# A change to a kernel

A Trainium2 kernel in raw Bass. Each change is traced through the code before it is run; then its result is given, and at the end why.

## The inputs

From the reference program:

~~~python
D_MODEL = 1024
BATCH = 1
SEQ = 256
DEPTH = 1
D_MIX = D_MODEL
D_CONV = D_MIX // 2
CONV_GROUPS = 8
D_GLA = D_MIX - D_CONV
GLA_HEADS = 4
HEAD_V = D_GLA // GLA_HEADS
HEAD_K = HEAD_V // 2
D_GLA_K = GLA_HEADS * HEAD_K
GATE_RANK = 16
GATE_NORMALIZER = 16.0
CHUNK = 64
D_FF = 2816
CONV_WIDTH = 3
EPS = 1e-6
SPLIT_SIZES = (D_CONV, D_CONV, D_CONV,
               D_GLA_K, D_GLA_K, D_GLA, D_GLA,
               GATE_RANK, GATE_RANK)
D_IN = sum(SPLIT_SIZES)
QBLK = 128
P_DIM = 256
MLA_HEADS = 8
Q_LORA = 256
KV_LORA = 128
NOPE_D = 64
ROPE_D = 32
V_D = 64
ROPE_THETA = 10000.0
ML_HEADS = 4
ML_HD = 128
ML_W = ML_HEADS * ML_HD
CONV_K = 4
MIX_W = MLA_HEADS * V_D + ML_W
IN_W = Q_LORA + KV_LORA + ROPE_D + ML_W + ML_W + ML_HEADS + ML_HEADS
N_GROUPS = 4
EXPERTS_PER_GROUP = 8
N_EXPERTS = N_GROUPS * EXPERTS_PER_GROUP
TOP_K = 2
D_EXPERT = 256
MOE_BLK = 128
_drawn_inputs = setup_inputs
def setup_inputs(seed=0):
    out = dict(first_inputs(seed))
    for name, value in second_inputs(seed + 1).items():
        if name != "x":
            out[name + "_2"] = value
    return out
def setup_inputs(seed=0):
    import zlib
    import numpy as np
    out = dict(_drawn_inputs(seed))
    spreads = {}
    factors = {'gate_bias_fwd': 2.871,
     'gate_bias_bwd': 2.804,
     'q_norm_g_2': 8.0,
     'kv_norm_g_2': 7.984,
     'conv_b_2': 3.882,
     'b_igate_2': 64.0,
     'mh_norm_g_2': 13.791,
     'ml_skip_2': 24.863,
     'b_router_group_2': 64.0,
     'b_router_expert_2': 42.057,
     'norm_ple_g_2': 64.0,
     'norm_ffn_g_2': 6.189}
    for name, (base, spread) in spreads.items():
        noise = np.random.default_rng([zlib.crc32(name.encode()), seed]).standard_normal(out[name].shape)
        drawn = base * np.exp(spread * noise) if base else spread * noise
        out[name] = jnp.asarray(drawn.astype(out[name].dtype))
    for name, factor in factors.items():
        out[name] = (out[name] * factor).astype(out[name].dtype)
    return out
~~~

## The kernel

This version passes the check below. Parts that the changes do not touch are left out, as marked.

~~~python
from contextlib import ExitStack
import numpy as np
import concourse.bass as bass
from concourse import mybir
F32 = mybir.dt.float32
F32R = mybir.dt.float32r
BF16 = mybir.dt.bfloat16
I32 = mybir.dt.int32
ALU = mybir.AluOpType
ACT = mybir.ActivationFunctionType
AX = mybir.AxisListType.X
P = 128
SEQ = 256
TB = SEQ // P
D = 1024
KD = D // P
EPS = 1e-6
NEG = -1e30
HEADS = 4
CH = 64
# ... lines 21 to 26 left out
A_HEADS = 8
# ... lines 28 to 32 left out
M_HEADS = 4
# ... lines 34 to 42 left out
UNIT = 4096
SLOTS = 6
RING = SLOTS + 6
PLE_AT = 42
NITEM = NCHUNK + 3
ROWS = (("norm_mix_pre", 8), ("norm_ffn_pre", 8), ("conv_a", 12), ("gate_bias_fwd", 2), ("gate_bias_bwd", 2),
        ("gla_head_norm", 1), ("norm_mix_g_2", 8), ("q_norm_g_2", 2), ("kv_norm_g_2", 1), ("conv_w_2", 16),
        ("conv_b_2", 4), ("mh_norm_g_2", 4), ("ml_skip_2", 4), ("norm_ffn_g_2", 8), ("norm_ple_g_2", 8))
def build(nc, a, out):
    with ExitStack() as ctx:
        sems = {}
        STEPS = {
            "pe_mix1": (("par_done", 1), ("turned_par", 1), ("lr_done", 1), ("q_done", 1), ("pre_done", 2), ("k_done", 1), ("v_done", 2), ("gc_done", 2),
                        ("scores_done", 4), ("kot_done", 2), ("gv_done", 2), ("kv_done", 3), ("gb_done", 2),
# ... lines 57 to 63 stand in the diff
                         ("exp_ready", 4), ("gc_ready", 2), ("kot_ready", 2), ("gb_ready", 2),
# ... lines 65 to 79 stand in the diff
            "pool_low": (("const2", 5), ("last_low", 1)),
            "landed_late": (("xm_landed", 16), ("last_landed", 16)),
# ... lines 82 to 86 left out
        for group, steps in STEPS.items():
            base = 0
# ... lines 89 to 91 left out
        def at(name, n):
            return n + shared[name][1] if name in shared else n
        def sig(name):
            name = shared[name][0] if name in shared else name
            if name not in sems:
                sems[name] = ctx.enter_context(nc.semaphore(name))
            return sems[name]
        def sb(name, shape, dt=F32):
            return ctx.enter_context(nc.sbuf_tensor(name, shape, dt))
        ps = ctx.enter_context(nc.psum_tensor("ps", [P, 8, 512], F32))
        x_tok = sb("x_tok", [P, TB, D])
        hh_at = -(-nc.sbuf_base // 32) * 32
        hh = sb("hh", [P, 2 * TB * D])
        hn = hh[:, 0:TB * D].rearrange("p (b d) -> p b d", b=TB)
        hT = hh[:, TB * D:2 * TB * D].rearrange("p (k t) -> p k t", k=KD)
        W_at = -(-nc.sbuf_base // 32) * 32
        W = sb("W", [P, SLOTS * UNIT])
# ... lines 109 to 114 left out
        ident = sb("ident", [P, P])
# ... lines 116 to 127 left out
        NAR = 19072 - (arena_at // 4 + 19072) % 8
        arena = sb("arena", [P, NAR])
# ... lines 130 to 132 left out
        def rounded(name, base, word, n):
            return nc.alloc_sbuf_tensor_at(name, [P, n], F32R, offset=base + 4 * word).ap()
# ... lines 135 to 139 left out
        off = [0]
        def take(n):
            o = off[0]
            off[0] += n
            assert off[0] <= NAR, off
            return arena[:, o:o + n]
        def v3(t, a_):
            return t.rearrange("p (a b) -> p a b", a=a_)
# ... lines 148 to 183 left out
        off[0] = 0
# ... lines 185 to 204 left out
        FRONT = NAR - 4 * UNIT
        assert off[0] <= FRONT
        off[0] = FRONT
# ... lines 208 to 213 left out
        w_up_parts = rounded("w_up_parts", arena_at, KEEP, 8192).rearrange("p (c part k n) -> p c part k n", c=4, part=2, k=KD)
        w_up_hl = [w_up_parts[:, :, part] for part in range(2)]
        uact_hl = [v4(t, 2, 2) for t in split_pair("uact", arena_at, KEEP + 8192, 1024)]
        hT_hl = [v3(t, KD) for t in split_pair("hT", W_at, 0, 2048)]
        w_dn_hl = [v3(t, 2) for t in split_pair("w_down", W_at, UNIT, 2048)]
        last_dn = [[t[:, 2 * i].rearrange("p k n -> p (k n)") for i in range(2)] for t in w_up_hl]
# ... lines 220 to 226 stand in the diff
        trig = v3(region[:, 256:384], TB)
        krt = v3(region[:, 384:512], TB)
# ... lines 229 to 233 left out
        wexp = v3(region, 4)
        kTa = v3(take(2048), A_HEADS)
        assert off[0] <= KEEP + UNIT
        off[0] = KEEP + UNIT
        cT = v3(take(768), 3)
        xmT = v3(take(4 * 259), 4)
# ... lines 240 to 242 left out
        off[0] = KEEP + 2 * UNIT
        szT = v3(take(1024), 4)
        xcT = v3(take(1024), 4)
        mqT = v3(take(1024), 4)
        hmt = v3(take(1024), 2)
        assert off[0] <= NAR
        off[0] = FRONT
        qTa = v3(take(2048), A_HEADS)
        v2 = v4(take(TB * A_HEADS * (VD + 1)), TB, A_HEADS)
        gat = v3(take(3 * 256), 3)
        assert off[0] <= KEEP
# ... lines 254 to 266 stand in the diff
        hden = small[:, 16:18]
        mmv = v3(small[:, 18:34], 8)
        mstd = small[:, 34:42]
        off[0] = ROUTE
# ... lines 271 to 300 left out
        HOMES = [spare[:]] + [W[:, s * UNIT:(s + 1) * UNIT] for s in (2, 3)]
        HOMES += [arena[:, FRONT + s * UNIT:FRONT + (s + 1) * UNIT] for s in range(3)]
        HOMES += [W[:, 0:UNIT], arena[:, FRONT + 3 * UNIT:FRONT + 4 * UNIT]]
        HOMES += [W[:, s * UNIT:(s + 1) * UNIT] for s in (1, 4, 5)]
        HOMES += [hh[:]]
        assert len(HOMES) == RING
# ... lines 307 to 313 stand in the diff
            return n - (n > PLE_AT)
        PW_ITEM = PLE_AT - 2
        pw = v3(ring(PW_ITEM)[:, 0:2048], 2)
        sgate = v3(ring(PLE_AT - 1)[:, 0:2048], 2)
        assert ring(NCHUNK) is HOMES[0] and ring(NCHUNK - 1) is HOMES[RING - 1]
# ... lines 319 to 322 left out
        def par_c(name, i, n=1):
            c = col[name] + i
            return par[:, c:c + n]
# ... lines 326 to 332 left out
        HIGH = (1, 4)
        PANEL_DONE = (("k_done", 1), ("v_done", 2), ("gc_done", 2), ("gv_done", 2), ("gb_done", 2), ("go_done", 2), ("y_done", 2))
        dense_low = [rounded(f"dense_low{s}", W_at, s * UNIT, UNIT) for s in RAW]
        dense_high = [rounded(f"dense_high{s}", W_at, s * UNIT, UNIT) for s in HIGH]
# ... lines 337 to 344 left out
        WO_PARTS = ((1, 0), (1, 1), (1, 2), (1, 3), (0, 0), (0, 1), (0, 2), (0, 3))
        def wo_part(h, q):
            return wo_high[q // 2][:, h, 2 * (q % 2):2 * (q % 2) + 2, :]
        PAN = [W[:, s * UNIT:(s + 1) * UNIT].rearrange("p (k n) -> p k n", k=KD) for s in range(SLOTS)]
# ... lines 349 to 358 left out
        wm = W[:, 3 * UNIT:3 * UNIT + 1536].rearrange("p (m h e) -> p m h e", m=3, h=M_HEADS)
# ... lines 360 to 366 left out
        OUT_PARTS = ((0, 0, 512, 5), (1, 0, 512, 7), (0, 512, 1024, 4), (1, 512, 768, 6), (1, 768, 1024, 0))
# ... lines 368 to 387 left out
        KV_AT = (((5, 0), (1, 0), (5, 256)), ((0, 0), (6, 0), (0, 256)))
# ... lines 389 to 392 left out
        def _(sp):
# ... lines 394 to 445 left out
            sp.dma_start(PAN[0], w_in2[:, :, C2_XM:C2_XM + 512]).then_inc(sig("xm_landed"), 16)
            sp.dma_start(PAN[1], w_in2[:, :, C2_Z:C2_Z + 512]).then_inc(sig("zw_landed"), 16)
            sp.dma_start(uq, a["w_uq_tok"]).then_inc(sig("uq_landed"), 16)
            sp.dma_start(ukv, a["w_ukv_2"][0]).then_inc(sig("uq_landed"), 16)
            sp.dma_start(wm[:, 0], a["w_mq_2"][0].rearrange("h d e -> d h e")).then_inc(sig("wm_landed"), 16)
            sp.dma_start(wm[:, 1], a["w_mk_2"][0].rearrange("h d e -> d h e")).then_inc(sig("wm_landed"), 16)
            sp.dma_start(wm[:, 2], a["w_mv_2"][0].rearrange("h d e -> d h e")).then_inc(sig("wm_landed"), 16)
            def load_chunk(n):
                g, j = divmod(chunk_of(n), CPG)
                sp.dma_start(ring(n), w_moe[g, j]).then_inc(sig(f"ring{n % RING}_landed"), 16)
            sp.wait_ge(sig("a2_used"), 1)
            sp.dma_start(PAN[5], w_o[:, :, 512:1024]).then_inc(sig("wo1_landed"), 16)
            sp.wait_ge(sig("zw_used"), 1)
            sp.dma_start(PAN[4], w_o[:, :, 0:512]).then_inc(sig("wo0_landed"), 16)
            def load_part(n, lo, hi):
                sp.dma_start(ring(n)[:, lo:hi], w_moe[0, n][:, lo:hi]).then_inc(sig(f"ring{n}_landed"), 16)
# ... lines 462 to 464 left out
            sp.wait_ge(sig("mv_done"), at("mv_done", 2))
            load_part(2, 0, 1536)
# ... lines 467 to 476 stand in the diff
            sp.wait_ge(sig("pv_done"), 4)
            load_part(3, 2048, 3088)
            sp.wait_ge(sig("y1_high"), 5)
            load_chunk(4)
            for n, (name, count) in enumerate((("half_used", 1), ("ym_ready", at("ym_ready", 2)), ("wo_used", 1), ("wo_used", 1),
# ... lines 482 to 485 left out
            for n in range(RING, NITEM):
# ... lines 487 to 493 left out
                if n == PLE_AT:
                    sp.dma_start(wple, a["w_ple_2"][0].rearrange("(k p) n -> p k n", p=P)).then_inc(sig(f"ring{n % RING}_landed"), 16)
                elif n < NCHUNK:
                    load_chunk(n)
                elif n == NCHUNK:
                    sp.dma_start(ring(n)[:, 0:UNIT // 2], w_moe[NGRP8 - 1, CPG - 1][:, 0:UNIT // 2]).then_inc(sig("last_landed"), 16)
                    sp.dma_start(ring(n)[:, UNIT // 2:UNIT], w_moe[NGRP8 - 1, CPG - 1][:, UNIT // 2:UNIT])\
                        .then_inc(sig(f"ring{n % RING}_landed"), 16)
# ... lines 502 to 515 left out
        def _(pool):
# ... lines 517 to 525 left out
            pool.affine_select(out=ident[:], in_=ident[:], compare_op=ALU.not_equal, fill=1.0, base=0,
                               pattern=[[-1, P]], channel_multiplier=1).then_inc(sig("ident_ready"), 1)
            pool.memset(rmask.rearrange("p (c t) -> p c t", t=CH)[:, :, 0:1], 0.0).then_inc(sig("rmask_ready"), 1)
            pool.affine_select(out=mask2[:, 0, :], in_=mask2[:, 0, :], compare_op=ALU.is_ge, fill=0.0, base=0,
                               pattern=[[1, P]], channel_multiplier=-1).then_inc(sig("mask_cut"), 1)
            pool.affine_select(out=mask2[:, 1, :], in_=mask2[:, 1, :], compare_op=ALU.is_ge, fill=0.0, base=0,
                               pattern=[[-1, P]], channel_multiplier=1).then_inc(sig("mask_cut"), 1)
            pool.wait_ge(sig("mask_cut"), 2)
            pool.affine_select(out=mask2[:, :, 0:CH], in_=mask2[:, :, 0:CH], compare_op=ALU.is_ge, fill=0.0,
                               base=CH - 1, pattern=[[0, 2], [0, CH]], channel_multiplier=-1).then_inc(sig("mask_cut"), 1)
            pool.affine_select(out=mask2[:, :, CH:P], in_=mask2[:, :, CH:P], compare_op=ALU.is_ge, fill=0.0,
                               base=-CH, pattern=[[0, 2], [0, CH]], channel_multiplier=1).then_inc(sig("mask_cut"), 1)
            pool.wait_ge(sig("dense_high"), 1)
            pool.tensor_tensor(piece(panel_hl(0)[1], 0, 0), piece(panel(0), 0, 0),
                               piece(panel_hl(0)[0], 0, 0).bitcast(F32), ALU.subtract).then_inc(sig("q_low"), 1)
# ... lines 541 to 555 left out
            pool.affine_select(out=sel4[0:4], in_=sel4[0:4], compare_op=ALU.not_equal, fill=-1.0, base=0,
                               pattern=[[-1, 4], [0, P]], channel_multiplier=1).then_inc(sig("const2"), 1)
            pool.wait_ge(sig("const2"), 1)
            pool.affine_select(out=cmask[:, 0:P], in_=cmask[:, 0:P], compare_op=ALU.is_ge, fill=NEG, base=0,
                               pattern=[[1, P]], channel_multiplier=-1).then_inc(sig("const2"), 1)
            pool.wait_ge(sig("const2"), 2)
            pool.affine_select(out=ustrict, in_=ustrict, compare_op=ALU.is_gt, fill=0.0, base=0,
                               pattern=[[1, P]], channel_multiplier=-1).then_inc(sig("const2"), 1)
            pool.wait_ge(sig("const2"), 3)
            pool.tensor_copy(counts[:, 0:P], ustrict).then_inc(sig("const2"), 1)
            pool.wait_ge(sig("const2"), 4)
# ... lines 567 to 586 stand in the diff
            pool.wait_ge(sig("mlp_done"), 1)
            pool.memset(xmT[:, :, 0:3], 0.0).then_inc(sig("edges_ready"), 1)
# ... lines 589 to 592 left out
            pool.wait_ge(sig("kr_ready"), at("kr_ready", 1))
            pool.tensor_copy(kTa[64:128, 1:A_HEADS, :], kTa[64:128, 0:1, :].broadcast_to([2 * ROPE, A_HEADS - 1, SEQ]))\
# ... lines 595 to 610 stand in the diff
            pool.wait_ge(sig("step_clear"), 1)
            pool.memset(SC.bitcast(F32), 0.0).then_inc(sig("step_clear"), 1)
# ... lines 613 to 624 left out
        def _(act):
            def link(ins, count=[0]):
                count[0] += 1
                ins.then_inc(sig("act_chain"), 1)
                act.wait_ge(sig("act_chain"), count[0])
            act.dma_start(prow[0:NROW, :], a["rows"]).then_inc(sig("rows_landed"), 16)
            act.dma_start(frow3, a["conv_ffn"][0].rearrange("t (r c) -> r t c", c=P)).then_inc(sig("frow_landed"), 16)
            def norm(r, halves=range(TB)):
                for b in halves:
# ... lines 634 to 641 left out
                    act.activation(stat[:, 4 * r + 2 + b:4 * r + 3 + b], stat[:, 4 * r + b:4 * r + b + 1], ACT.Sqrt,
                                   bias=epsc[:]).then_inc(sig("std_ready"), 1)
            def hand_over(r, b):
# ... lines 645 to 654 left out
                act.activation(stat[:, 42 + 4 * r + b:43 + 4 * r + b], stat[:, 40 + 4 * r + b:41 + 4 * r + b], ACT.Sqrt,
                               bias=stat[:, 61:62]).then_inc(sig("ystd_ready"), 1)
# ... lines 657 to 767 left out
            def conv_mlp(p, q, h, more=True):
# ... lines 769 to 774 left out
                for g, c in ((0, cgt[q]), (1, cvt[q])):
                    for i in range(2):
                        w = cwp[q][:, 6 * g + 3 * i + 1:6 * g + 3 * i + 2]
                        act.activation(c[:, i, :], ps[:, 2 * q + i, 256 * g:256 * g + 256], ACT.Copy,
                                       scale=w).then_inc(sig("centre_done"), 1)
# ... lines 780 to 823 left out
            def round_out(parts):
                for h, q in parts:
                    act.wait_ge(sig(f"wo{h}_landed"), 16)
                    if q >= 2:
                        act.wait_ge(sig("z2_late"), at("z2_late", 1))
                    act.copy(wo_part(h, q), PAN[4 + h][:, 2 * q:2 * q + 2, :]).then_inc(sig("dense_high"), 1)
# ... lines 830 to 842 left out
            for h in range(2):
                act.wait_ge(sig("xm_done"), at("xm_done", h + 1))
                for c in (2 * h, 2 * h + 1):
                    act.copy(proj_high[:, c], PAN[1][:, :, c * P:c * P + P]).then_inc(sig("dense_high"), 1)
                act.copy(xmT[:, 2 * h:2 * h + 2, 3:259], v3(ps[:, 6 + h, :], 2)).then_inc(sig("xm_ready"), 1)
            act.wait_ge(sig("cT_ready"), at("cT_ready", 2))
            act.copy(cT_hl[0], cT).then_inc(sig("ct_high"), 1)
            act.wait_ge(sig("uq_landed"), at("uq_landed", 32))
            for j in range(3):
                raw, high, _ = latent_piece(j)
                act.copy(high, raw).then_inc(sig("lat_high"), 1)
            round_out(WO_PARTS[0:2])
            for h in range(2):
                act.wait_ge(sig(("z2_done", "z2_late")[h]), at(("z2_done", "z2_late")[h], 1))
                act.activation(szT[:, 2 * h:2 * h + 2, :], v3(ps[:, 2 + h, :], 2), ACT.Silu).then_inc(sig("sz_ready"), 1)
            for n in range(2):
                conv, xc, qn = (("conv2_done", "xc_ready", "qn_ready"), ("conv2_late", "xc_late", "qn_late"))[n]
                for h in (2 * n, 2 * n + 1):
                    act.wait_ge(sig(conv), at(conv, h - 2 * n + 1))
                    act.activation(xcT[:, h, :], xcT[:, h, :], ACT.Silu, bias=par_c("conv_b_2", h)).then_inc(sig(xc), 1)
                for hp in (2 * n, 2 * n + 1):
                    if n == 0:
                        round_out(WO_PARTS[2 + hp:3 + hp])
                    act.wait_ge(sig("qa_done"), at("qa_done", hp + 1))
                    act.mul(qTa[0:64, 2 * hp:2 * hp + 2, :], v3(ps[0:64, hp, :], 2), A_SCALE).then_inc(sig(qn), 1)
            for hp in range(4):
                act.wait_ge(sig("ka_done"), at("ka_done", hp + 1))
                act.copy(kTa[0:64, 2 * hp:2 * hp + 2, :], v3(ps[0:64, 4 + hp, :], 2)).then_inc(sig("kn_ready"), 1)
# ... lines 871 to 902 stand in the diff
                act.copy(h1[0][:, 0:4, b * P:(b + 1) * P], v3(ps[:, b, :], 4)).then_inc(sig("y1_high"), 1)
                if b == 0:
                    act.wait_ge(sig("mvar_ready"), 1)
                    act.activation(mstd, mstd, ACT.Sqrt, bias=epsc[:]).then_inc(sig("mstd_ready"), 1)
            for b in range(TB):
                act.wait_ge(sig("ym_ready"), at("ym_ready", b + 1))
                act.copy(h1[0][:, 4:8, b * P:(b + 1) * P], hT[:, 4:8, b * P:(b + 1) * P]).then_inc(sig("y1_high"), 1)
            act.wait_ge(sig("pT_done"), at("pT_done", 1))
            act.copy(pT, v3(ps[:, 0, :], 2)).then_inc(sig("pT_ready"), 1)
            norm(3)
            act.wait_ge(sig("gsub_ready"), at("gsub_ready", 1))
            act.activation(g4[1], g4[1], ACT.Exp).then_inc(sig("rt_exp"), 1)
# ... lines 915 to 919 left out
            act.activation(sm[4], sm[4], ACT.Exp).then_inc(sig("rt_exp"), 1)
# ... lines 921 to 923 left out
            def act_step(n):
# ... lines 925 to 927 left out
                act.copy(aT, v3(ps[:, 3, 0:256], 2)).then_inc(sig("aT_ready"), 1)
# ... lines 929 to 955 left out
            def gated(n):
                b, lo, hi, bank = OUT_PARTS[n]
# ... lines 958 to 960 left out
            def squared(n):
                b, lo, hi, _ = OUT_PARTS[n]
# ... lines 963 to 1005 left out
        def _(dve):
            def link(ins, count=[0]):
                count[0] += 1
                ins.then_inc(sig("dve_chain"), 1)
                dve.wait_ge(sig("dve_chain"), count[0])
# ... lines 1011 to 1352 left out
            for j in range(3):
                raw, high, low = latent_piece(j)
                dve.wait_ge(sig("lat_high"), at("lat_high", j + 1))
                dve.tensor_tensor(low, raw, high.bitcast(F32), ALU.subtract).then_inc(sig("lat_low"), 1)
            def conv2(n):
                done = ("conv2_done", "conv2_late")[n]
                for h in (2 * n, 2 * n + 1):
                    dve.wait_ge(sig("xm_ready"), at("xm_ready", n + 1))
                    for tap in range(4):
# ... lines 1362 to 1367 left out
                        else:
                            dve.scalar_tensor_tensor(xcT[:, h, :], src, w, xcT[:, h, :], ALU.mult, ALU.add).then_inc(sig(done), 1)
# ... lines 1370 to 1379 left out
            dve.tensor_copy(ufl, ps[:, 6, 8:16]).then_inc(sig("ucol_ready"), 1)
            for h in range(M_HEADS):
                dve.wait_ge(sig(("negM_done", "negM_late")[h // 2]), at(("negM_done", "negM_late")[h // 2], 1))
                m = ps[:, (7, 4)[h // 2], 256 * (h % 2):256 * (h % 2) + 256]
                dve.scalar_tensor_tensor(wexp[:, h, 0:256], m, ucol[:, h:h + 1], cmask, ALU.add, ALU.add)\
                   .then_inc(sig("warg_half"), 1)
                dve.scalar_tensor_tensor(wexp[:, h, 256:384], m[:, 128:256], ucol[:, 4 + h:5 + h], cmask[:, 0:P],
                                         ALU.add, ALU.add).then_inc(sig("warg_ready"), 1)
            dve.wait_ge(sig("warg_half"), 4)
            dve.sem_inc(sig("warg_all"), 1)
# ... lines 1390 to 1407 stand in the diff
                if h == 0:
# ... lines 1409 to 1418 stand in the diff
            def moments(h):
# ... lines 1420 to 1423 left out
            def attended(n):
                b, hq, bank = PV[n]
                o = v3(ps[:, bank, 0:4 * (VD + 1)], 4)
                r = rsum[:, b, 4 * hq:4 * hq + 4]
                dve.wait_ge(sig("pv_done"), n + 1)
# ... lines 1429 to 1437 stand in the diff
                dve.tensor_tensor(h1[1][o], src, h1[0][o].bitcast(F32), ALU.subtract).then_inc(sig("y1_low"), 1)
            weigh(0)
            weigh(1)
# ... lines 1441 to 1451 stand in the diff
            lower_out(0, 0, 0, v3(ps[:, 0, :], 4))
            attended(3)
            moments(2)
            moments(3)
# ... lines 1456 to 1459 left out
            for b in range(TB):
                for h in range(M_HEADS):
                    v = hmt[:, b, h * P:(h + 1) * P]
                    dve.tensor_scalar(v, v, mmv[:, 2 * h + b, 0:1], mstd[:, 2 * h + b:2 * h + b + 1],
# ... lines 1464 to 1470 stand in the diff
                link(dve.tensor_tensor(y, v3(ps[:, 2 + b, :], 4), szT[:, :, b * P:(b + 1) * P], ALU.mult))
                if b == 1:
                    lower_out(2, 4, 0, hT[:, 4:8, 0:P])
                dve.tensor_tensor(y, y, xcT[:, :, b * P:(b + 1) * P], ALU.add).then_inc(sig("ym_ready"), 1)
            dve.wait_ge(sig("ym_ready"), at("ym_ready", 2))
            lower_out(3, 4, 1, hT[:, 4:8, P:SEQ])
# ... lines 1477 to 1546 left out
            def lower_slots(half, n):
                bank, name = ((3, "ypa_ready"), (2, "ypb_ready"))[half]
# ... lines 1549 to 1668 left out
        def _(pe):
# ... lines 1670 to 2000 left out
            for b in range(TB):
                product(ps[:, b, :], [t[:, 2, b * P:(b + 1) * P] for t in cT_hl],
                        [t.rearrange("p (h c) -> p h c", h=A_HEADS)[:, :, NOPE:P] for t in ukv_hl], True, True).then_inc(sig("v2_done"), 1)
# ... lines 2004 to 2006 left out
            def gate(m, banks, name, free):
                for n in range(2):
# ... lines 2009 to 2011 left out
                    for i in range(2):
                        h = 2 * n + i
                        last = pe.matmul(ps[:, banks[n], 256 * i:256 * i + 256], wm[:, m, h, :], xcT[:, h, :], start=True, stop=True)
                    last.then_inc(sig(name), 1)
# ... lines 2016 to 2039 stand in the diff
                    pe.wait_ge(sig("pm_ready"), h)
                pe.matmul(ps[:, 6, 0:256], mkT[:, h, 0:P], mqT[:, h, :], start=True, stop=True)
                pe.matmul(ps[:, 6, 256:384], mkT[:, h, P:SEQ], mqT[:, h, P:SEQ], start=True, stop=True).then_inc(sig("qk_done"), 1)
            def num(h):
                pe.wait_ge(sig("pm_ready"), h + 1)
                if h >= 1:
                    pe.wait_ge(sig("hm_ready"), h)
                else:
                    pe.wait_ge(sig("mv_ready"), at("mv_ready", 2))
                p_ = pm[h % 2]
                pe.matmul(ps[:, 2, 0:129], p_[:, 0:P], vext[:, 0, h, :], start=True, stop=True)
                pe.matmul(ps[:, 2, 129:258], p_[:, P:2 * P], vext[:, 0, h, :], start=True, stop=False)
# ... lines 2052 to 2071 stand in the diff
                if n == 0:
                    pe.wait_ge(sig("mv_ready"), at("mv_ready", 2))
                o = v3(ps[:, bank, 0:4 * (VD + 1)], 4)
                for kb in range(b + 1):
                    for hh in range(4):
                        h = 4 * hq + hh
                        e = EB[:, h, :] if kb else EA[:, h, b * P:(b + 1) * P]
# ... lines 2079 to 2105 stand in the diff
            def turn_o(b):
                pe.wait_ge(sig("o_ready"), 3 + b)
                for k in range(4):
                    last = pe.transpose(ps[:, b, k * P:(k + 1) * P], otok[:, b, k * P:(k + 1) * P], ident[:])
                last.then_inc(sig("oT_done"), 1)
            turn_o(0)
            attend(3)
# ... lines 2113 to 2170 left out
            def set_sum(b, half):
                if half == 0:
                    pe.wait_ge(sig("x_ready"), 4 + b + 1)
                return pe.matmul(ps[:, 4 + 2 * b + half, :], ident[:], x_tok[:, b, 512 * half:512 * half + 512], start=True, stop=False,
                                 skip_group_check=True)
# ... lines 2176 to 2390 left out
~~~

## The check

Each version is built for the chip and then run in the instruction-level simulator with its race detector on. The run must end, and the outputs must be finite and agree with the reference within bounds. A version can fail by a data race, a semaphore race, a deadlock, NaN or inf, wrong values, a read of memory that it has not written, or a refusal by the build. The simulator fills memory that was never written with NaN and refuses most reads of bytes that still belong to an earlier tile. The race detector takes semaphore waits and drains, with what follows from them, as order. Queue order serves between TensorE's matmuls and transposes, except in the row-tile case below; on another engine it does not order a compute instruction's write after an earlier compute instruction's read, whatever the distance. It also counts as data races, when nothing orders them, two engines on one PSUM bank and 32-partition quadrant, reads included; two matmuls from different row tiles of one tiling mode into one bank and quadrant; and two Pool instructions in which different Q7 cores both read or both write the same 16 partitions, the cores being counted from each operand's start partition. A wait on an engine's compute instruction covers its earlier compute instructions. Most reads of SBUF or PSUM bytes last written under another tensor's name are refused, padding included.

## Change 1, to the kernel above

~~~diff
--- before.py
+++ after.py
@@ -57,7 +57,7 @@
                         ("o_done", 2), ("go_done", 2), ("onT_done", 2), ("u_done", 3), ("u_turned", 1)),
             "pe_mix2": (("c_done", 2), ("xm_done", 2), ("cT_done", 2), ("turned_done", 1), ("z2_done", 1),
                         ("gT_done", 1), ("negM_done", 1), ("z2_late", 1), ("negM_late", 1), ("qa_done", 4), ("ka_done", 4), ("v2_done", 2),
-                        ("mq_done", 2), ("sa_done", 6), ("mk_done", 2), ("mv_done", 2), ("nt_done", 1)),
+                        ("mq_done", 2), ("sa_done", 3), ("mk_done", 2), ("sa_late", 3), ("mv_done", 2)),
             "pe_route": (("oT_done", 2), ("hmT_done", 2), ("pT_done", 1), ("y2_done", 2), ("logits_done", 2), ("rank_done", 1),
                          ("pw_done", 4), ("half_back", 1)),
             "act_mix1": (("lr_ready", 1), ("q_ready", 1), ("ln_ready", 1), ("k_ready", 1), ("v_ready", 2),
@@ -65,15 +65,15 @@
                          ("osq_ready", 1), ("ostd_ready", 1), ("sgo_ready", 2), ("uc_ready", 3)),
             "act_mix2": (("cs_ready", 1), ("cstd_ready", 1), ("gln_ready", 1), ("xm_ready", 2), ("ct_high", 1), ("lat_high", 3), ("sz_ready", 2),
                          ("xc_ready", 2), ("qn_ready", 2), ("xc_late", 2), ("qn_late", 2), ("kn_ready", 4), ("v2_ready", 2), ("mq_ready", 2),
-                         ("floor_ready", 1), ("wexp_ready", 4), ("mk_ready", 2), ("mv_ready", 2), ("nm_high", 2),
-                         ("skip_ready", 4), ("e_ready", 6), ("pT_ready", 1)),
+                         ("floor_ready", 1), ("raw_ready", 3), ("wexp_ready", 1), ("mk_ready", 2), ("raw_late", 3), ("wexp_late", 3),
+                         ("mv_ready", 2), ("e_ready", 6), ("pT_ready", 1)),
             "dve_mix1": (("params_out", 3), ("z_ready", 2), ("rest_half", 1), ("cum_ready", 1), ("qk_ready", 6), ("PT_ready", 4),
                          ("m_ready", 2), ("conv_a", 9), ("ya_ready", 1), ("oms_ready", 1), ("on_ready", 2),
                          ("yb_ready", 2)),
             "dve_mix2": (("gz_ready", 2), ("cn_ready", 4), ("gk_ready", 4), ("cT_ready", 2), ("kr_ready", 1), ("csq_ready", 1),
                          ("gi_ready", 1), ("gates_ready", 1), ("ct_low", 1), ("lat_low", 3), ("conv2_done", 2), ("ucol_ready", 1),
                          ("qr_ready", 2), ("conv2_late", 2), ("qr_late", 2),
-                         ("max_ready", 12), ("nmax_ready", 1), ("nm_ready", 1)),
+                         ("max_ready", 6)),
             "landed_root": (("q0_landed", 16), ("uq_landed", 32)),
             "landed_root2": (("q1_landed", 16), ("wm_landed", 48)),
             "pool_root": (("q_low", 1), ("krope_spread", 1)),
@@ -220,7 +220,8 @@
         assert KEEP + 8192 + 2048 <= NAR
         off[0] = KEEP
         csq = take(256)
-        nmax, nmaxh, rsum = (v3(take(16), TB) for _ in range(3))
+        nmax, rsum = (v3(take(16), TB) for _ in range(2))
+        off[0] += 16
         off[0] += 208
         region = take(1536)
         ang, turns, arg, sc = (v4(region[:, 64 * n:64 * n + 64], TB, 2) for n in range(4))
@@ -254,13 +255,17 @@
         EA = v3(hh[:, 0:TB * D], A_HEADS)
         EB = v3(gbc[:], A_HEADS)
         otok = v3(kTa.rearrange("p h t -> p (h t)")[:, 0:1024], TB)
-        selr = rounded("selr", W_at, 3 * UNIT + 1536, 1024)
-        nm = rounded("nm", W_at, 3 * UNIT + 2560, 256)
-        selw = W[:, 3 * UNIT + 3008:3 * UNIT + 4032]
-        mrow = nc.alloc_sbuf_tensor_at("mrow", [P, 384], BF16, offset=W_at + 4 * (3 * UNIT + 2816)).ap()
-        SA = ((0, 0, 4, 4), (0, 4, 4, 5), (1, 0, 2, 6), (1, 2, 2, 7), (1, 4, 2, 0), (1, 6, 2, 1))
+        mrow = nc.alloc_sbuf_tensor_at("mrow", [P, 384], BF16, offset=W_at + 4 * (3 * UNIT + 1536)).ap()
+        SA = ((0, 0, 4, 4), (1, 0, 2, 6), (1, 2, 2, 7), (0, 4, 4, 5), (1, 4, 2, 0), (1, 6, 2, 1))
         ST = ((0, 0, 2), (0, 2, 2), (1, 0, 4), (0, 4, 2), (0, 6, 2), (1, 4, 4))
-        PV = ((0, 0, 3), (1, 0, 4), (0, 1, 5), (1, 1, 7))
+        ST_BANK = (3, 7, 0, 1, 3, 7)
+        PV = ((0, 0, 4), (1, 0, 5), (0, 1, 0), (1, 1, 1))
+        raw_homes = [W[:, 3 * UNIT + 2048 + 512 * n:3 * UNIT + 2560 + 512 * n] for n in range(4)]
+        raw_homes += [arena[:, FRONT + 512 * n:FRONT + 512 * n + 512] for n in range(2)]
+        raw = [v3(t, heads) for t, (_, _, heads, _) in zip(raw_homes, SA)]
+        def raw_block(b, h, kb):
+            n, h0 = [(n, h0) for n, (b_, h0, heads, _) in enumerate(SA) if b_ == b and h0 <= h < h0 + heads][0]
+            return raw[n][:, h - h0, kb * P:(kb + 1) * P]
         pm = [junk[:, 384 * q:384 * q + 384] for q in range(2)]
         ucol = stat[:, 52:60]
         ufl = small[:, 0:8]
@@ -307,7 +312,7 @@
         def ring(n):
             return HOMES[n % RING]
         def landings(n):
-            return 16 * (n // RING + 1) + (0, 0, 32, 32, 0, 16, 0, 0, 0, 0, 0, 0)[n % RING]
+            return 16 * (n // RING + 1) + (0, 0, 16, 32, 0, 16, 0, 0, 0, 0, 0, 0)[n % RING]
         def item(chunk):
             return chunk + (chunk >= PLE_AT)
         def chunk_of(n):
@@ -467,10 +472,8 @@
             load_part(3, 3088, UNIT)
             sp.wait_ge(sig("conv2_late"), at("conv2_late", 2))
             load_part(5, 0, 1800)
-            sp.wait_ge(sig("sel_built"), 8)
-            load_part(2, 3008, UNIT)
             sp.wait_ge(sig("st_done"), 6)
-            load_part(2, 1536, 3008)
+            load_part(2, 1536, UNIT)
             load_part(3, 0, 2048)
             sp.wait_ge(sig("num_done"), 4)
             load_part(5, 1800, UNIT)
@@ -567,20 +570,9 @@
             pool.memset(counts[:, P:2 * P], 1.0).then_inc(sig("const2"), 1)
             pool.wait_ge(sig("const2"), 5)
             pool.wait_ge(sig("up_low"), (NPAIR - 1) * 4)
-            pool.memset(mrow[0:1, 0:CH], 0.0).then_inc(sig("sel_built"), 1)
-            pool.memset(mrow[0:1, CH:P], 1.0).then_inc(sig("sel_built"), 1)
-            pool.memset(mrow[0:1, P:3 * P], NEG).then_inc(sig("sel_built"), 1)
-            pool.memset(selw, 0.0).then_inc(sig("sel_built"), 1)
-            pool.wait_ge(sig("sel_built"), 4)
-            pool.tensor_copy(nm, selw[:, 0:256]).then_inc(sig("sel_built"), 1)
-            pool.wait_ge(sig("sel_built"), 5)
-            for n in range(2):
-                pool.affine_select(out=v3(selw[0:64 * n + 8], A_HEADS), in_=v3(selw[0:64 * n + 8], A_HEADS), compare_op=ALU.not_equal,
-                                   fill=1.0, base=-64 * n, pattern=[[-1, A_HEADS], [0, P]],
-                                   channel_multiplier=1).then_inc(sig("sel_built"), 1)
-                pool.wait_ge(sig("sel_built"), 6 + n)
-            pool.tensor_copy(selr, selw).then_inc(sig("sel_built"), 1)
-            pool.wait_ge(sig("sel_built"), 8)
+            pool.memset(mrow[0:1, 0:CH], 1.0).then_inc(sig("mask_built"), 1)
+            pool.memset(mrow[0:1, CH:P], 0.0).then_inc(sig("mask_built"), 1)
+            pool.memset(mrow[0:1, P:3 * P], NEG).then_inc(sig("mask_built"), 1)
             pool.wait_ge(sig("down_high"), 2 * (NPAIR - 1) + 1)
             pool.tensor_tensor(last_dn[1][0], DN[0][:, 0], last_dn[0][0].bitcast(F32), ALU.subtract).then_inc(sig("last_low"), 1)
             pool.wait_ge(sig("last_low"), at("last_low", 1))
@@ -595,16 +587,22 @@
                 .then_inc(sig("krope_spread"), 1)
             pool.wait_ge(sig("krope_spread"), at("krope_spread", 1))
             pool.wait_ge(sig("conv2_late"), at("conv2_late", 2))
-            for n, (h, q) in enumerate(WO_PARTS):
+            def lower_wo(n):
+                h, q = WO_PARTS[n]
                 o = (slice(None), slice(2 * q, 2 * q + 2))
                 pool.wait_ge(sig("dense_high"), 32 + 8 + n + 1)
                 pool.tensor_tensor(wo_low[h][o], PAN[4 + h][o], wo_part(h, q).bitcast(F32), ALU.subtract).then_inc(sig("dense_rest"), 1)
                 pool.wait_ge(sig("dense_rest"), 4 + n + 1)
-            pool.wait_ge(sig("skip_ready"), at("skip_ready", 4))
+            for n in range(6):
+                lower_wo(n)
+            pool.wait_ge(sig("mk_done"), at("mk_done", 2))
             pool.tensor_tensor(xcT[:], xcT[:], szT[:], ALU.mult).then_inc(sig("gates_folded"), 1)
             pool.wait_ge(sig("gates_folded"), 1)
-            pool.tensor_tensor(szT[:], szT[:], par_c("mh_norm_g_2", 0, 4).unsqueeze(2).broadcast_to([P, 4, SEQ]),
-                               ALU.mult).then_inc(sig("gates_folded"), 1)
+            for n, (t, name) in enumerate(((xcT, "ml_skip_2"), (szT, "mh_norm_g_2"))):
+                pool.tensor_tensor(t[:], t[:], par_c(name, 0, 4).unsqueeze(2).broadcast_to([P, 4, SEQ]), ALU.mult).then_inc(sig("gates_folded"), 1)
+            pool.wait_ge(sig("gates_folded"), 3)
+            lower_wo(6)
+            lower_wo(7)
             pool.wait_ge(sig("y2_done"), at("y2_done", 2))
             pool.wait_ge(sig("krope_spread"), at("krope_spread", 1))
             pool.memset(Yp.bitcast(F32), 0.0).then_inc(sig("step_clear"), 1)
@@ -871,32 +869,39 @@
             for b in range(TB):
                 act.wait_ge(sig("v2_done"), at("v2_done", b + 1))
                 act.copy(v2[:, b, :, 0:VD], v3(ps[:, b, :], A_HEADS)).then_inc(sig("v2_ready"), 1)
-            round_out(WO_PARTS[4:5])
             for h in range(2):
                 act.wait_ge(sig("mq_done"), at("mq_done", h + 1))
                 act.copy(mqT[:, 2 * h:2 * h + 2, :], v3(ps[:, 2 + h, :], 2)).then_inc(sig("mq_ready"), 1)
-            round_out(WO_PARTS[5:6])
             act.wait_ge(sig("ucol_ready"), at("ucol_ready", 1))
             act.activation(ufl, ufl, ACT.Exp, scale=-1.0).then_inc(sig("floor_ready"), 1)
-            for h in range(M_HEADS):
+            def exp_scores(n):
+                b, h, heads, bank = SA[n]
+                nk = P * (b + 1)
+                act.wait_ge(sig("max_ready"), at("max_ready", n + 1))
+                if n >= 4:
+                    act.wait_ge(sig("sa_late"), at("sa_late", 3))
+                for hh in range(heads):
+                    last = act.activation(raw[n][:, hh, :], ps[:, bank, nk * hh:nk * hh + nk], ACT.Exp, bias=nmax[:, b, h + hh:h + hh + 1])
+                last.then_inc(sig("raw_ready" if n < 3 else "raw_late"), 1)
+            def exp_gate(h):
                 act.wait_ge(sig("warg_ready"), h + 1)
-                act.activation(wexp[:, h, :], wexp[:, h, :], ACT.Exp).then_inc(sig("wexp_ready"), 1)
-            round_out(WO_PARTS[6:8])
+                act.activation(wexp[:, h, :], wexp[:, h, :], ACT.Exp).then_inc(sig("wexp_late" if h else "wexp_ready"), 1)
+            for n in range(3):
+                exp_scores(n)
+            exp_gate(0)
             for h in range(2):
                 act.wait_ge(sig("mk_done"), at("mk_done", h + 1))
                 act.mul(mkT[:, 2 * h:2 * h + 2, :], v3(ps[:, 2 + h, :], 2), float(P) ** -0.5).then_inc(sig("mk_ready"), 1)
+            for n in range(3, 6):
+                exp_scores(n)
+            for h in range(1, M_HEADS):
+                exp_gate(h)
             for b in range(TB):
                 act.wait_ge(sig("mv_done"), at("mv_done", b + 1))
                 act.copy(vext[:, b, :, 0:128], v3(ps[:, 4 + b, :], 4)).then_inc(sig("mv_ready"), 1)
-            act.wait_ge(sig("nt_done"), at("nt_done", 1))
-            act.wait_ge(sig("sel_built"), 5)
-            for r in (0, 64):
-                act.copy(nm[r:r + A_HEADS], ps[r:r + A_HEADS, 7, 0:256]).then_inc(sig("nm_high"), 1)
-            for h in range(M_HEADS):
-                act.activation(xcT[:, h, :], xcT[:, h, :], ACT.Copy, scale=par_c("ml_skip_2", h)).then_inc(sig("skip_ready"), 1)
             for n, (kb, h, heads) in enumerate(ST):
                 act.wait_ge(sig("st_done"), n + 1)
-                act.activation((EA, EB)[kb][:, h:h + heads, :], v3(ps[:, n % 2, :], heads), ACT.Exp).then_inc(sig("e_ready"), 1)
+                act.copy((EA, EB)[kb][:, h:h + heads, :], v3(ps[:, ST_BANK[n], :], heads)).then_inc(sig("e_ready"), 1)
             act.activation(small[:, 8:9], epsc[:], ACT.Sqrt).then_inc(sig("table_ready"), 1)
             for b in range(TB):
                 act.wait_ge(sig("oT_done"), at("oT_done", b + 1))
@@ -1390,18 +1395,21 @@
             turned_q(0)
             conv2(1)
             turned_q(1)
+            dve.wait_ge(sig("wo0_landed"), 16)
+            dve.wait_ge(sig("z2_late"), at("z2_late", 1))
+            dve.wait_ge(sig("dense_high"), 32 + 8 + 4)
+            for h, q in WO_PARTS[4:8]:
+                dve.tensor_copy(wo_part(h, q), PAN[4 + h][:, 2 * q:2 * q + 2, :]).then_inc(sig("dense_high"), 1)
             for n, (b, h, heads, bank) in enumerate(SA):
                 nk = P * (b + 1)
-                m = v3(ps[:, bank, 0:heads * nk], heads)
-                dve.wait_ge(sig("sa_done"), at("sa_done", n + 1))
-                dve.tensor_reduce(nmax[:, b, h:h + heads], m[:, :, 0:nk - CH], AX, ALU.max, negate=True).then_inc(sig("max_ready"), 1)
-                dve.tensor_reduce(nmaxh[CH:P, b, h:h + heads], m[CH:P, :, nk - CH:nk], AX, ALU.max, negate=True)\
+                done = ("sa_done", "sa_late")[n // 3]
+                dve.wait_ge(sig(done), at(done, n % 3 + 1))
+                dve.tensor_reduce(nmax[:, b, h:h + heads], v3(ps[:, bank, 0:heads * nk], heads), AX, ALU.max, negate=True)\
                    .then_inc(sig("max_ready"), 1)
-            dve.wait_ge(sig("max_ready"), at("max_ready", 2 * len(SA)))
-            dve.tensor_tensor(nmax[CH:P], nmax[CH:P], nmaxh[CH:P], ALU.min).then_inc(sig("nmax_ready"), 1)
             def weigh(h):
                 dve.wait_ge(sig("qk_done"), h + 1)
-                dve.wait_ge(sig("wexp_ready"), at("wexp_ready", h + 1))
+                done = "wexp_late" if h else "wexp_ready"
+                dve.wait_ge(sig(done), at(done, max(h, 1)))
                 dve.tensor_tensor(pm[h % 2], ps[:, 6, 0:384], wexp[:, h, :], ALU.mult).then_inc(sig("pm_ready"), 1)
             def divide(h):
                 dve.wait_ge(sig("num_done"), h + 1)
@@ -1409,10 +1417,8 @@
                     dve.wait_ge(sig("floor_ready"), at("floor_ready", 1))
                 nd = ps[:, 2, 0:258].rearrange("p (b e) -> p b e", b=2)
                 den = hden[:, 0:2]
-                link(dve.tensor_copy(den.unsqueeze(2), nd[:, :, 128:129]))
-                link(dve.scalar_tensor_tensor(den, den, -1.0, den, ALU.mult, ALU.max))
-                link(dve.tensor_tensor(den.unsqueeze(2), den.unsqueeze(2),
-                                       ufl.rearrange("p (b h) -> p b h", b=2)[:, :, h:h + 1], ALU.max))
+                link(dve.scalar_tensor_tensor(den.unsqueeze(2), nd[:, :, 128:129], 0.0,
+                                              ufl.rearrange("p (b h) -> p b h", b=2)[:, :, h:h + 1], ALU.abs_max, ALU.max))
                 link(dve.reciprocal(den, den))
                 dve.tensor_tensor(hmt.rearrange("p b (h e) -> p b h e", h=4)[:, :, h, :], nd[:, :, 0:128],
                                   den.unsqueeze(2).broadcast_to([P, 2, P]), ALU.mult).then_inc(sig("hm_ready"), 1)
@@ -1429,9 +1435,6 @@
                 link(dve.reciprocal(r.unsqueeze(2), o[:, :, VD:VD + 1]))
                 dve.tensor_tensor(v3(otok[:, b, 256 * hq:256 * hq + 256], 4), o[:, :, 0:VD],
                                   r.unsqueeze(2).broadcast_to([P, 4, VD]), ALU.mult).then_inc(sig("o_ready"), 1)
-            dve.wait_ge(sig("nm_high"), at("nm_high", 2))
-            dve.tensor_tensor(nm[64:64 + A_HEADS], ps[64:64 + A_HEADS, 7, 0:256], nm[64:64 + A_HEADS].bitcast(F32),
-                              ALU.subtract).then_inc(sig("nm_ready"), 1)
             def lower_out(n, k, b, src):
                 o = (slice(None), slice(k, k + 4), slice(b * P, b * P + P))
                 dve.wait_ge(sig("y1_high"), 3 + n + 1)
@@ -1441,11 +1444,11 @@
             divide(0)
             weigh(2)
             divide(1)
+            weigh(3)
             attended(0)
             attended(1)
             moments(0)
             moments(1)
-            weigh(3)
             divide(2)
             attended(2)
             divide(3)
@@ -1464,7 +1467,7 @@
                                       ALU.subtract, ALU.mult).then_inc(sig("hmn_ready"), 1)
                 if b == 0:
                     lower_out(1, 0, 1, v3(ps[:, 1, :], 4))
-            dve.wait_ge(sig("gates_folded"), 2)
+            dve.wait_ge(sig("gates_folded"), 3)
             for b in range(TB):
                 dve.wait_ge(sig("hmT_done"), at("hmT_done", b + 1))
                 y = hT[:, 4:8, b * P:(b + 1) * P]
@@ -2016,24 +2019,24 @@
             gate(0, (2, 3), "mq_done", ((("qn_late", 1), ("qr_late", 1)), (("qn_late", 2), ("qr_late", 2))))
             pe.wait_ge(sig("krope_spread"), at("krope_spread", 1))
             pe.wait_ge(sig("kn_ready"), at("kn_ready", 4))
-            for n, (b, h, heads, bank) in enumerate(SA):
+            def scores(n):
+                b, h, heads, bank = SA[n]
                 nk = P * (b + 1)
                 if n >= 4:
                     pe.wait_ge(sig("v2_ready"), at("v2_ready", n - 3))
                 for hh in range(heads):
-                    last = pe.matmul(ps[:, bank, nk * hh:nk * hh + nk], qTa[:, h + hh, b * P:(b + 1) * P], kTa[:, h + hh, 0:nk],
-                                     start=True, stop=True)
-                last.then_inc(sig("sa_done"), 1)
+                    pe.matmul(ps[:, bank, nk * hh:nk * hh + nk], qTa[:, h + hh, b * P:(b + 1) * P], kTa[:, h + hh, 0:nk],
+                              start=True, stop=False, skip_group_check=True)
+                pe.matmul(v3(ps[:, bank, 0:heads * nk], heads)[:, :, nk - CH:nk], mrow[0:1, 0:P], mrow[0:1, P:P + CH * heads],
+                          start=False, stop=True, skip_group_check=True).then_inc(sig(("sa_done", "sa_late")[n // 3]), 1)
+            pe.wait_ge(sig("mask_built"), 3)
+            for n in range(3):
+                scores(n)
             gate(1, (2, 3), "mk_done", ((("mq_ready", 1),), (("mq_ready", 2),)))
-            for b in range(TB):
-                pe.wait_ge(sig("max_ready"), at("max_ready", 2 * b + 2))
-                for h in range(M_HEADS):
-                    last = pe.matmul(ps[:, 4 + b, h * P:(h + 1) * P], xmT[:, h, 3 + b * P:3 + (b + 1) * P], wm[:, 2, h, :],
-                                     start=True, stop=True)
-                last.then_inc(sig("mv_done"), 1)
+            for n in range(3, 6):
+                scores(n)
             def qk(h):
                 if h == 0:
-                    pe.wait_ge(sig("max_ready"), at("max_ready", 6))
                     pe.wait_ge(sig("mq_ready"), at("mq_ready", 2))
                     pe.wait_ge(sig("mk_ready"), at("mk_ready", 2))
                 else:
@@ -2052,20 +2055,24 @@
                 pe.matmul(ps[:, 2, 129:258], p_[:, 2 * P:3 * P], vext[:, 1, h, :], start=False, stop=True).then_inc(sig("num_done"), 1)
             def turned_scores(n):
                 kb, h, heads = ST[n]
-                nq = 512 // heads
-                o = v3(ps[:, n % 2, :], heads)
+                o = v3(ps[:, ST_BANK[n], :], heads)
                 if n < 2:
-                    pe.wait_ge(sig("max_ready"), at("max_ready", 10 + 2 * n))
+                    pe.wait_ge(sig("mk_ready"), at("mk_ready", 2))
+                elif n < 4:
+                    pe.wait_ge(sig("raw_late"), at("raw_late", n))
                 else:
-                    pe.wait_ge(sig("e_ready"), at("e_ready", n - 1))
+                    pe.wait_ge(sig("e_ready"), at("e_ready", n - 3))
                 for hh in range(heads):
-                    pe.matmul(o[:, hh, :], v3(selr, A_HEADS)[0:72, h + hh, :], nm[0:72, kb * P:SEQ], start=(hh == 0), stop=False,
-                              skip_group_check=True)
-                pe.matmul(o[:, :, 0:CH], mrow[0:1, 0:P], mrow[0:1, P:P + CH * heads], start=False, stop=False, skip_group_check=True)
-                for hh in range(heads):
-                    last = pe.matmul(o[:, hh, :], kTa[:, h + hh, kb * P:(kb + 1) * P], qTa[:, h + hh, kb * P:SEQ], start=False, stop=True,
-                                     skip_group_check=True)
+                    for b in range(kb, TB):
+                        last = pe.transpose(o[:, hh, (b - kb) * P:(b - kb + 1) * P], raw_block(b, h + hh, kb), ident[:])
                 last.then_inc(sig("st_done"), 1)
+            def mix_values():
+                pe.wait_ge(sig("raw_late"), at("raw_late", 1))
+                for b in range(TB):
+                    for h in range(M_HEADS):
+                        last = pe.matmul(ps[:, 4 + b, h * P:(h + 1) * P], xmT[:, h, 3 + b * P:3 + (b + 1) * P], wm[:, 2, h, :],
+                                         start=True, stop=True)
+                    last.then_inc(sig("mv_done"), 1)
             def attend(n):
                 b, hq, bank = PV[n]
                 pe.wait_ge(sig("e_ready"), at("e_ready", 3 * hq + 2 + b))
@@ -2079,27 +2086,21 @@
                         last = pe.matmul(o[:, hh, :], e, v2[:, kb, h, :], start=(kb == 0 and hh == 0), stop=(kb == b),
                                          skip_group_check=True)
                 last.then_inc(sig("pv_done"), 1)
-            pe.wait_ge(sig("nmax_ready"), at("nmax_ready", 1))
-            for b in range(TB):
-                for r in (0, 64):
-                    last = pe.matmul(ps[r:r + A_HEADS, 7, b * P:(b + 1) * P], nmax[:, b, :], ident[:], start=True, stop=True)
-            last.then_inc(sig("nt_done"), 1)
-            qk(0)
-            pe.wait_ge(sig("nm_ready"), at("nm_ready", 1))
-            pe.wait_ge(sig("sel_built"), 8)
             turned_scores(0)
             turned_scores(1)
+            qk(0)
+            mix_values()
             qk(1)
+            turned_scores(2)
             num(0)
-            turned_scores(2)
             turned_scores(3)
             qk(2)
+            turned_scores(4)
             num(1)
+            turned_scores(5)
+            qk(3)
             attend(0)
             attend(1)
-            turned_scores(4)
-            turned_scores(5)
-            qk(3)
             num(2)
             attend(2)
             num(3)
~~~

### Trace

1. The hunks in the diff's order.
- STEPS: `sa_done` splits into `sa_done` 3 and `sa_late` 3. `nt_done`, `nm_high`, `skip_ready`, `nmax_ready` and `nm_ready` go, `raw_ready`, `raw_late` and `wexp_late` come, and `max_ready` becomes 6.
- `nmaxh` becomes 16 skipped words.
- `selr`, `nm`, `selw` go. `mrow` moves to slot 3 word 1536. `raw_homes` take slot 3 words 2048-4095 and arena FRONT words 0-1023. SA is reordered; ST_BANK and PV change banks.
- The extra entry in `landings` for ring 2 falls from 32 to 16.
- SP: ring 2 loads in two parts.
- Pool: only three memsets of `mrow`, with 1 and 0 swapped; the order of `lower_wo` and the gate folding changes.
- ACT: `exp_scores` and `exp_gate`; ST results are now copied, not exponentiated.
- DVE: four wo roundings, one max reduction per SA entry, a shorter `divide`, `weigh(3)` earlier, `gates_folded` 3.
- PE: scores get a mask matmul, `turned_scores` becomes transposes, `mix_values` moves.

2. Space and ring loads. `wm` ends at slot 3 word 1536. `mrow`, 384 bf16, is 192 words: 1536-1727. Raw 0-3 fill 2048-4095. SP loads 0-1536 after `mv_done` 2 and 1536-4096 after `st_done` 6. Two landings give 32 = 16 + 16, which matches `landings`. Raw 4 and 5 lie on `qTa` heads 0-3; `act.wait_ge(sig("sa_late"), at("sa_late", 3))` puts their writes after the last score matmul, and ring 3's words 0-2048 load after `st_done` 6.

3. Shared counts. PE order is mq 2, scores 0-2, mk 2, scores 3-5, mv 2, as STEPS lists them. ACT order is floor, raw 3, wexp 1, mk 2, raw 3, wexp 3, mv 2, e 6, pT. `max_ready` counts one per SA entry. These agree.

4. `dense_high`: ACT makes parts 0-3, reaching 44. DVE has `dve.wait_ge(sig("dense_high"), 32 + 8 + 4)` before adding four more. Could two engines mix their increments? After parts 0-3 no ACT increment of it is printed, so by the printed lines Pool's waits 45-48 are met by DVE alone.

5. Mask orientation. Queries are now on the PSUM partitions. `mrow[0:1, 0:CH]` = 1 gives NEG to queries 0-63 of a block in its last 64 key columns. For b = 1, nk = 256, columns 192-255. The earlier code reduced those columns only on partitions 64-127, so the intended mask is the same. Moving width is 64 × 4 = 256 for n = 0 and 128 for n = 1, within words 128-383 of `mrow`. The shapes fit, and the memsets precede through `mask_built` 3.

6. Does the mask matmul add to the scores? Run n = 0: b = 0, heads = 4, bank 4, nk = 128. The loop issues four matmuls with `start=True, stop=False, skip_group_check=True`, to columns 0-127, 128-255, 256-383 and 384-511. The Trainium skill's PSUM page states that a `first_mm` matmul clears the written bits of the whole 2 KiB bank on the quadrants written, not only its own columns. After head 0, bits 0-127 are set. Head 1's start clears them and sets 128-255. After head 3 only bits 384-511 are set; the data of heads 0-2 remain.
Then `mrow` × NEG is written with `start=False` to columns 64-127, 192-255, 320-383 and 448-511. By the same page, a clear bit means overwrite. Only head 3's columns 448-511 accumulate. For heads 0-2, partitions 0-63 get -1e30, as wanted, but partitions 64-127 get 0 × NEG = 0 in place of their scores.

7. The other trips. n = 1: b = 1, 2 heads, bank 6, columns 0-255 and 256-511. Head 1's start clears head 0's bits, so columns 192-255 of head 0 become 0 on partitions 64-127. Head 1 is right. n = 5, bank 1, heads 6 and 7: head 6 is damaged, head 7 right. Does `skip_group_check=True` prevent this? It names a check and changes no start flag. The former `turned_scores` had `start=(hh == 0)`, and `attend` still has `start=(kb == 0 and hh == 0)`; the new score loop has no such condition.

8. Does anything raise NaN or a refusal there? Every column was written, so the overwritten words are finite 0 or -1e30. The max reduction and `exp_scores` read the same words, so every exponent is at most 0 and each row's maximum gives 1. The sum is positive and the reciprocal finite. The result is a finite but different softmax.

9. Is the damage visible? For queries 64-127 of each block, the 64 nearest keys (own chunk) get score 0 instead of q·k, in heads 0-2, 4-6 for block 0 and heads 0, 2, 4, 6 for block 1. The inputs scale `q_norm_g_2` by 8 and `kv_norm_g_2` by about 8, so real scores are large and the weights change wholesale. These rows flow through `otok`, `h1` and the output projection, and then into the routing.

10. Bank order around scores. Banks 4-7 are freed by `kn_ready` 4, banks 0 and 1 by `v2_ready` 1 and 2. `qk(0)` in bank 6 waits `mk_ready` 2, which ACT increments after `exp_scores(1)` read bank 6, itself after DVE's max. `mix_values` in banks 4 and 5 waits `raw_late` 1, after exps 0 and 3. ST banks: 3 and 7 by `mk_ready`, 0 by `raw_late` 2, 1 by `raw_late` 3, 3 again by `e_ready` 1, 7 by `e_ready` 2. `attend(2)` in bank 0 waits `e_ready` 5. No conflict appears.

11. Transposes: ST 0 takes heads 0 and 1 from raw 0 and raw 1; ST 3 takes heads 4 and 5 from raw 3 and raw 4, under `raw_late` 3; ST 5 takes raw 4 and 5. All are written under `W` or `arena`, the names read.

12. Progress. `weigh(1)` needs `wexp_late` 1, after exps 3-5, whose scores PE issued before `turned_scores(0)`. `weigh(3)` follows `divide(1)`, so `pm[1]` is free and `qk(3)` needs only `pm_ready` 3. `num(3)` needs `divide(2)`, behind `attended(1)`, whose `attend(1)` precedes it. No cycle. Pool folds `xcT` after `mk_done` 2, and scales `szT` after `gates_folded` 1.

13. `divide`: |x| from `abs_max` with 0.0, then max with `ufl`; one PSUM input and one SBUF input. It equals the former chain.

14. Weighing: no race, deadlock or refusal shows in printed lines; the later users of banks 4-7 are partly left out. The certain fault on every schedule is the repeated `start=True` in `scores`, which makes the mask overwrite rather than add. The forecast is finite, wrong outputs.

Verdict before the run: it gives wrong values (chance of passing: 5 in 100).

### Result

The version was refused by the build.

~~~text
IndexError: too many indices for AP: access pattern is 1-dimensional, but 3 were indexed
  line 2389, in kernel: build(nc, args, out)
  line 622, in build: @block.scalar
  line 890, in _: exp_scores(n)
  line 884, in exp_scores: last = act.activation(raw[n][:, hh, :], ps[:, bank, nk * hh:nk * hh + nk], ACT.Exp, bias=nmax[:, b, h + hh:h + hh + 1])
~~~

## Trying a fix

Two faults. The message: in block scalar, `exp_scores` indexes `raw[n][:, hh, :]` with three indices, but `raw[n]` has one dimension. Change 1 names its list of score views `raw` in `build`, while the same scalar function already runs `raw, high, _ = latent_piece(j)`. That assignment makes `raw` local to the function, so the nested `exp_scores` sees the last latent piece, likely a two-dimensional AP; `raw[0]` leaves one dimension. The list needs a name that no engine function rebinds; renaming it in its definition, `raw_block` and `exp_scores` leaves both latent loops alone. The second fault is step 6's: `start=True` on every head clears the bank's written bits, so the mask overwrites earlier heads. Only head 0 may start the group, as `attend` does.

~~~diff
--- before.py
+++ after.py
@@ -263,8 +263,8 @@
         raw_homes = [W[:, 3 * UNIT + 2048 + 512 * n:3 * UNIT + 2560 + 512 * n] for n in range(4)]
         raw_homes += [arena[:, FRONT + 512 * n:FRONT + 512 * n + 512] for n in range(2)]
-        raw = [v3(t, heads) for t, (_, _, heads, _) in zip(raw_homes, SA)]
+        raw_scores = [v3(t, heads) for t, (_, _, heads, _) in zip(raw_homes, SA)]
         def raw_block(b, h, kb):
             n, h0 = [(n, h0) for n, (b_, h0, heads, _) in enumerate(SA) if b_ == b and h0 <= h < h0 + heads][0]
-            return raw[n][:, h - h0, kb * P:(kb + 1) * P]
+            return raw_scores[n][:, h - h0, kb * P:(kb + 1) * P]
         pm = [junk[:, 384 * q:384 * q + 384] for q in range(2)]
         ucol = stat[:, 52:60]
@@ -882,5 +882,5 @@
                     act.wait_ge(sig("sa_late"), at("sa_late", 3))
                 for hh in range(heads):
-                    last = act.activation(raw[n][:, hh, :], ps[:, bank, nk * hh:nk * hh + nk], ACT.Exp, bias=nmax[:, b, h + hh:h + hh + 1])
+                    last = act.activation(raw_scores[n][:, hh, :], ps[:, bank, nk * hh:nk * hh + nk], ACT.Exp, bias=nmax[:, b, h + hh:h + hh + 1])
                 last.then_inc(sig("raw_ready" if n < 3 else "raw_late"), 1)
             def exp_gate(h):
@@ -2027,5 +2027,5 @@
                 for hh in range(heads):
                     pe.matmul(ps[:, bank, nk * hh:nk * hh + nk], qTa[:, h + hh, b * P:(b + 1) * P], kTa[:, h + hh, 0:nk],
-                              start=True, stop=False, skip_group_check=True)
+                              start=(hh == 0), stop=False, skip_group_check=True)
                 pe.matmul(v3(ps[:, bank, 0:heads * nk], heads)[:, :, nk - CH:nk], mrow[0:1, 0:P], mrow[0:1, P:P + CH * heads],
                           start=False, stop=True, skip_group_check=True).then_inc(sig(("sa_done", "sa_late")[n // 3]), 1)
~~~

The new name reaches the six three-dimensional views from every function. Head 0 clears the bank, the later heads overwrite their disjoint columns and set their bits, and the mask then adds to all heads. No count, wait or address changes. The risk is a fault the build refusal hid: the `abs_max` form in `divide`, a group whose only `stop=True` covers part of the bank, or a race with left-out lines. The printed orders hold, so passing is more likely than not. Chance of passing: 77 in 100.

The patched version was refused by the build.

~~~text
DOES NOT COMPILE: (TensorScalarPtr: I-2399)Source Kernel "kernel:"File "kernel.py",line 1420 [INTERNAL_ERROR] [NCC_IXCG864] ISA check failed
 6# 0x0000557E53ED059B in bin/walrus_driver
[cut]
~~~

### A second try, on top of the first

The first try's two causes are not contradicted: the `IndexError` is gone and every engine function is now traced. A later fault that it hid shows; values are still untested. The compiler's ISA check rejects a TensorScalarPtr, I-2399, at line 1420; the output is cut and names no field. By position, line 1420 is the new `scalar_tensor_tensor` in `divide`, the only printed instruction that change 1 gives `ALU.abs_max`, with 0.0, a PSUM view and a stepped `ufl`. Likely `abs_max` is the refused field. A repair must yield max(|x|, floor) with accepted forms. Negating and comparing straight from PSUM would need two PSUM inputs, so x goes to `den` first. The former three linked instructions do exactly that, and only this line is undone.

~~~diff
--- before.py
+++ after.py
@@ -1418,6 +1418,8 @@
                 nd = ps[:, 2, 0:258].rearrange("p (b e) -> p b e", b=2)
                 den = hden[:, 0:2]
-                link(dve.scalar_tensor_tensor(den.unsqueeze(2), nd[:, :, 128:129], 0.0,
-                                              ufl.rearrange("p (b h) -> p b h", b=2)[:, :, h:h + 1], ALU.abs_max, ALU.max))
+                link(dve.tensor_copy(den.unsqueeze(2), nd[:, :, 128:129]))
+                link(dve.scalar_tensor_tensor(den, den, -1.0, den, ALU.mult, ALU.max))
+                link(dve.tensor_tensor(den.unsqueeze(2), den.unsqueeze(2),
+                                       ufl.rearrange("p (b h) -> p b h", b=2)[:, :, h:h + 1], ALU.max))
                 link(dve.reciprocal(den, den))
                 dve.tensor_tensor(hmt.rearrange("p b (h e) -> p b h e", h=4)[:, :, h, :], nd[:, :, 0:128],
~~~

The three instructions stood in the kernel that passed, on the same operands, so the compiler takes them. Each `link` counts itself on `dve_chain`, so two more per head disturb no wait, and `den` still becomes max(|x|, floor) before the reciprocal. No space changes. What remains is whatever the refusal hid: a race or a semaphore race in the new bank order, the group flags of the score banks, or a left-out line that relies on a removed wait. Chance of passing: 80 in 100.

The patched version passed the check.

The build and the simulator accept the patched version, which was not run on a chip. The patch cures the faults; it gives up the shortened chain in `divide`. No run tested `start=(hh == 0)` alone. "Would need two PSUM inputs" holds for a single instruction that forms max(-x, x), but it does not force the copy: `max(-x, ufl)` into `den`, then `max(x, den)`, reads PSUM once per instruction. "Likely a two-dimensional AP" guesses at the left-out `latent_piece`.

## Why change 1 failed

The first refusal is decided by Python's scoping rule, not by a rule of the chip: a name assigned anywhere in a function is local to the whole of it, and its inner helpers read that local. Before the change no printed helper of the scalar function read an outer value by that name, so the assignment in the latent loop did no harm. `raw_block` stands in `build`, outside the engine functions, and always saw the list.

The second refusal comes from the compiler's ISA check: that the language can write an instruction does not make it encodable. The former chain in `divide` used `ALU.mult` and `ALU.max` on SBUF operands. The runs bear out that the fused form is refused.

For the scores, the Trainium skill's PSUM page gives the rule: a starting matmul clears the written bits of its whole bank on the quadrants it writes. Earlier no matmul accumulated onto these scores, so the repeated start was harmless.

On a chip. The build refuses this version, so no program exists and nothing reaches a chip.

The trace in hindsight. Step 11 closed the name question with "All are written under `W` or `arena`, the names read", and asked where the views lie, not which object `exp_scores` reaches by the name. Step 2 spoke of "Raw 4 and 5" on the same assumption. Step 14's "no race, deadlock or refusal shows in printed lines" was false: the first refusal was readable.

Step 13 compared the values of the two forms in `divide` and found them equal. It did not ask whether the fused form can be encoded, and the second run shows that it is refused.

Steps 6 to 9 named the repeated `start=True` before the `start=False` mask matmul. That reasoning stands, but no run showed the wrong values, since the build stopped first. The counts of damaged heads in steps 7 and 9 recount correctly. Step 5's "words 128-383 of `mrow`" names the wrong unit: they are bf16 elements, and the whole of `mrow` is only 192 words, as step 2 says. The verdict of wrong values therefore missed how the version would fail.

To carry over. When a change adds an outer variable that a nested engine function reads, search that whole function for any assignment to the same name, loop unpackings included, because one such assignment hides the outer value from its inner helpers too. When it fuses instructions, equal arithmetic is not enough: ask also whether the compiler accepts the new form.
